# A change to a kernel

A Trainium2 kernel in Tile. Each change is traced through the code before it is run; then its result is given, and at the end why.

## The inputs

From the reference program:

~~~python
D_MODEL = 1024
BATCH = 1
SEQ = 1024
DEPTH = 2
GRID_W = 64
CTX_LEN = 256
NORM_EPS = 1e-6
GLA_HEADS = 4
GLA_DK = 64
GLA_DV = 128
GLA_KW = GLA_HEADS * GLA_DK
GLA_WIDTH = GLA_HEADS * GLA_DV
GLA_GATE_RANK = 16
GLA_TAU = 16.0
GLA_CHUNK = 64
SWA_HEADS = 8
SWA_KV_HEADS = 2
SWA_GROUP = SWA_HEADS // SWA_KV_HEADS
SWA_HD = 64
SWA_WIDTH = SWA_HEADS * SWA_HD
SWA_KVW = SWA_KV_HEADS * SWA_HD
WINDOW = 128
ATT_BLOCK = 128
ROPE_THETA = 10000.0
ROPE_AXIS_DIM = SWA_HD // 2
MIX_WIDTH = GLA_WIDTH + SWA_WIDTH
N_EXPERTS = 16
N_GROUPS = 4
EXPERTS_PER_GROUP = N_EXPERTS // N_GROUPS
TOP_K = 2
D_EXPERT = 512
MOE_BLOCK = 256
IN_SIZES = (GLA_KW, GLA_KW, GLA_WIDTH, GLA_WIDTH, GLA_GATE_RANK, GLA_GATE_RANK, SWA_WIDTH, SWA_KVW, SWA_KVW)
IN_COLS = sum(IN_SIZES)
kernel_name = 'hybrid_gla_swa_moe_dit_block'
_drawn_inputs = setup_inputs
def setup_inputs(seed: int = 0) -> dict:
    key = jax.random.key(seed)
    ks = jax.random.split(key, 24)
    f32 = jnp.float32
    D = D_MODEL
    def nrm(k, shape, s):
        return jax.random.normal(k, shape, f32) * s
    return {
        'x': nrm(ks[0], (BATCH, SEQ, D), 1.0),
        'c': nrm(ks[1], (BATCH, D), 1.0),
        'ctx': nrm(ks[2], (BATCH, CTX_LEN, D), 1.0),
        'c_ctx': nrm(ks[3], (D,), 1.0),
        'w_ada': nrm(ks[4], (DEPTH, D, 6 * D), 0.5 * D ** -0.5),
        'b_ada': nrm(ks[5], (DEPTH, 6 * D), 0.02),
        'norm1': 1.0 + nrm(ks[6], (DEPTH, D), 0.02),
        'norm2': 1.0 + nrm(ks[7], (DEPTH, D), 0.02),
        'w_in': nrm(ks[8], (DEPTH, D, IN_COLS), D ** -0.5),
        'gla_up_f': nrm(ks[9], (DEPTH, GLA_GATE_RANK, GLA_KW), GLA_GATE_RANK ** -0.5),
        'gla_bias_f': nrm(ks[10], (DEPTH, GLA_KW), 0.1),
        'gla_up_b': nrm(ks[11], (DEPTH, GLA_GATE_RANK, GLA_KW), GLA_GATE_RANK ** -0.5),
        'gla_bias_b': nrm(ks[12], (DEPTH, GLA_KW), 0.1),
        'gla_norm': 1.0 + nrm(ks[13], (DEPTH, GLA_WIDTH), 0.02),
        'swa_sink': nrm(ks[14], (DEPTH, SWA_HEADS), 1.0),
        'w_out': nrm(ks[15], (DEPTH, MIX_WIDTH, D), MIX_WIDTH ** -0.5),
        'w_router': nrm(ks[16], (D, N_EXPERTS), D ** -0.5),
        'b_router': nrm(ks[17], (N_EXPERTS,), 0.01),
        'w_gate': nrm(ks[18], (DEPTH, N_EXPERTS, D, D_EXPERT), D ** -0.5),
        'w_up': nrm(ks[19], (DEPTH, N_EXPERTS, D, D_EXPERT), D ** -0.5),
        'w_down': nrm(ks[20], (DEPTH, N_EXPERTS, D_EXPERT, D), D_EXPERT ** -0.5),
        'final_norm': 1.0 + nrm(ks[21], (D,), 0.02),
    }
def setup_inputs(seed=0):
    import zlib
    import numpy as np
    out = dict(_drawn_inputs(seed))
    spreads = {}
    factors = {'gla_norm': 3.634, 'swa_sink': 8.0, 'final_norm': 2.749}
    for name, (base, spread) in spreads.items():
        noise = np.random.default_rng([zlib.crc32(name.encode()), seed]).standard_normal(out[name].shape)
        drawn = base * np.exp(spread * noise) if base else spread * noise
        out[name] = jnp.asarray(drawn.astype(out[name].dtype))
    for name, factor in factors.items():
        out[name] = (out[name] * factor).astype(out[name].dtype)
    return out
~~~

## The kernel

This version passes the check below. Parts that the changes do not touch are left out, as marked.

~~~python
from contextlib import ExitStack
import numpy as np
import concourse.bacc as bacc
import concourse.bass as bass
import concourse.tile as tile
from concourse import mybir
from concourse.bass import ds
from concourse.bass_utils import run_bass_kernel_spmd
from concourse.masks import make_identity
F32 = mybir.dt.float32
F16 = mybir.dt.float16
BF16 = mybir.dt.bfloat16
I32 = mybir.dt.int32
AF = mybir.ActivationFunctionType
OP = mybir.AluOpType
# ... lines 16 to 18 left out
D = 1024
# ... lines 20 to 22 left out
DEPTH = 2
NLAT = 8
NT = 10
KD = 8
# ... lines 27 to 35 left out
NE = 16
# ... lines 37 to 40 left out
W_UP = 1024.0
A_UP = 32.0
DOWN = 2.0 ** -15
# ... lines 44 to 57 left out
def body(tc, x, c, ctx, c_ctx, w_ada, b_ada, norm1, norm2, w_in, gla_up_f, gla_bias_f, gla_up_b,
# ... lines 59 to 61 left out
    PE, V, S, G = nc.tensor, nc.vector, nc.scalar, nc.gpsimd
    dma = nc.sync.dma_start
# ... lines 64 to 69 left out
    pool = lambda name, bufs=1, **k: tc.tile_pool(name=name, bufs=bufs, reuse_waits="tile", **k)
    K = root.enter_context(pool("const"))
    dr = root.enter_context(pool("dram", space=DRAM))
    small = root.enter_context(pool("small", 3))
    gx = root.enter_context(pool("gx", 2))
    cur = {"phase": ""}
    def psum(st, **tags):
        for tag, (banks, bufs) in tags.items():
            cur["ps_" + tag] = st.enter_context(pool(f"ps_{tag}_{cur['phase']}", bufs, space=PSUM)), banks
    def ps_tile(tag):
        p, banks = cur["ps_" + tag]
        return p.tile([128, 512 * banks], F32, name="ps_" + tag)
    def tp_tile():
        return cur["ps_tp"][0].tile([128, 8, 128], F16, name="ps_tp")
    idh = K.tile([128, 128], F16, name="idh")
    make_identity(nc, idh)
    idf = K.tile([128, 128], F32, name="idf")
    make_identity(nc, idf)
    idb = K.tile([128, 128], BF16, name="idb")
    make_identity(nc, idb)
    def selmask(name, dt, base_val, fill, pattern, cm, base=0):
        t = K.tile([128, 128], dt, name=name)
# ... lines 92 to 98 left out
    for i in range(DEPTH):
        sk8.append(K.tile([128, 2, SH], F32, name=f"sk8{i}"))
        dma(sk8[i][:, 0], bcast(swa_sink[i], SH))
        V.tensor_scalar(sk8[i][:, 1], sk8[i][:, 0], -1.0, None, op0=OP.mult)
    one = K.tile([128, 1], F16, name="one")
    G.memset(one, 1.0)
    ones = one.to_broadcast([128, 128])
    mhalf = K.tile([128, 16], F32, name="mhalf")
    G.memset(mhalf, -0.5)
    posd = K.tile([128, 4], F32, name="posd")
    for j in range(4):
        G.memset(posd[:, j:j + 1], 4.0 - j)
    ebase = K.tile([128, NE], F32, name="ebase")
    G.iota(ebase, pattern=[[CAP, NE]], base=0, channel_multiplier=0, allow_small_or_imprecise_dtypes=True)
    x1dr = [dr.tile([TOK + 128, D], F32, name=f"x1dr{i}") for i in range(DEPTH)]
    h2dr = dr.tile([TOK, 2 * D], F16, name="h2dr")
    idxdr = [dr.tile([NE * CAP, 16], I32, name=f"idxdr{i}") for i in range(DEPTH)]
    moddr = dr.tile([DEPTH * 8, D], F32, name="moddr")
# ... lines 117 to 122 left out
    cur["phase"] = "init"
    psum(su, mm=(1, 2), tp=(1, 2))
    K0 = su.enter_context(pool("k0"))
    crow = K0.tile([16, 128], F32, name="crow")
    dma(crow[0:8], c.rearrange("o (k p) -> (o k) p", p=128))
    dma(crow[8:16], c_ctx.rearrange("(k p) -> k p", p=128))
    cact = K0.tile([16, 128], F32, name="cact")
    S.activation(cact, crow, AF.Silu)
    cps = ps_tile("mm")
    PE.transpose(cps[:, 0:16], cact, idf[0:16, 0:16])
    nrow = K0.tile([16, 128], F32, name="nrow")
    dma(nrow, norm1.rearrange("i (k p) -> (i k) p", p=128))
    PE.transpose(cps[:, 16:32], nrow, idf[0:16, 0:16])
    n1T = K.tile([128, DEPTH, KD], F32, name="n1T")
    V.tensor_copy(n1T.rearrange("p i k -> p (i k)"), cps[:, 16:32])
    cT = K.tile([128, KD, 32], F32, name="cT")
# ... lines 139 to 141 left out
    def raw_tile():
        cur["n"] = (cur.get("n", 0) + 1) % len(cur["raw"])
        return cur["raw"][cur["n"]].tile([128, 2048], F32, name="raw")
    def ada_load(i, j, k, src=None):
        r = src.tile([128, 2048], F32, name="raw", bufs=1) if src else raw_tile()
        dma(r, w_ada[i, k * 128:(k + 1) * 128, j * 2048:(j + 1) * 2048])
        return r
    def ada_mm(ps, k, r, start, stop, pin=lambda q: q):
        for g in range(4):
            pin(PE.matmul(ps[32 * g:32 * g + 32], cT[:, k, :], r[:, g * 512:(g + 1) * 512], start=start, stop=stop,
# ... lines 152 to 154 left out
        m = ap.tile([128, 512], F32, name="adam")
        dma(m, bass.AP(tensor=b_ada.tensor, offset=b_ada[i, j * 2048:].offset, ap=[[512, 4], [0, 32], [1, 512]]))
        return m
    def ada_end(i, j, m, ps_fn):
        if j == 0:
            ps = ps_fn().rearrange("p (c g r) -> p c g r", c=4, g=4)
            for q in range(4):
                PE.transpose(ps[:, q].rearrange("p g r -> p (g r)"), m[:, q * 128:(q + 1) * 128], idf)
            modT[i] = K.tile([128, 4, 4, 2], F32, name="modT")
            V.tensor_scalar(modT[i][:, :, 0:2], ps[:, :, 0:2, 0:2], A_UP, None, op0=OP.mult)
            nT = n1T[:, i].rearrange("p (h c) -> p c h", h=2)
            for v in range(2):
                V.scalar_tensor_tensor(modT[i][:, :, 2:4, v], ps[:, :, 2:4, v], 1.0, nT, op0=OP.add, op1=OP.mult)
            return
        for v in range(2):
            r0 = 8 * i + 4 * v + 2 * j - 2
            dma(moddr[r0:r0 + 2].rearrange("q (h c) -> (q h) c", h=2), m.rearrange("(g v) c -> v g c", v=32)[v])
    def ada_steps(i, js, ap, ps_fn, n, pin=lambda q: q, src=None):
        todo = [(j, k) for j in js for k in range(0, KD, n)]
# ... lines 174 to 177 left out
        while todo:
            j, k = todo.pop(0)
# ... lines 180 to 184 left out
            if k + n == KD:
# ... lines 186 to 191 left out
    def expert_loads(i, raws):
        def load(n, top=NE - 1, eng=nc.sync):
# ... lines 194 to 205 left out
    def load_mod(i, v, q):
        t = cur["mod"].tile([128, D], F32, name="mod")
        dma(t, bcast(moddr[8 * i + 4 * v + q - 2], D))
        return t
    def rms_scale(ss, n, up, eps=EPS):
        k = ss.shape[1]
        v = small.tile([128, 16], F32, name="rs_v")
        V.tensor_scalar(v[:, :k], ss, 1.0 / (n * up * up), eps / (up * up), op0=OP.mult, op1=OP.add)
        r = small.tile([128, 16], F32, name="rs_r")
        G.tensor_tensor(r[:, :k], v[:, :k], mhalf[:, :k], OP.pow)
        return r[:, :k]
    def modnorm(p, xt, A, B, nb):
        h = p.tile([128, D], F32, name="lnh", bufs=nb)
        ss = small.tile([128, 1], F32, name="ln_ss")
        S.activation(h, xt, AF.Square, accum_out=ss)
# ... lines 221 to 227 stand in the diff
            PE.transpose(ps[:, k], src[:, k * 128:(k + 1) * 128], idh)
        if eng is S:
            S.copy(dst, ps)
        else:
            V.tensor_copy(dst, ps)
    def split(hi, lo, raw, scale, pin=lambda q: q):
        pin(S.mul(hi, raw, scale))
        pin(V.scalar_tensor_tensor(lo, raw, scale, hi, op0=OP.mult, op1=OP.subtract))
    def load_w(pool_, i, cols):
        n = sum(b - a for a, b in cols)
        r = raw_tile()
        rv = r[:, 0:KD * n].rearrange("p (k c) -> p k c", k=KD)
# ... lines 240 to 243 left out
        def ready():
            wh = pool_.tile([128, KD, n], F16, name="wh")
            wl = pool_.tile([128, KD, n], F16, name="wl")
            split(wh, wl, rv, W_UP, tc.keep_in_program_order)
            return wh, wl
        return ready
    def fills(p):
        per = NE * CAP // 128
        zi = p.tile([128, per, 16], I32, name="zi", bufs=1)
        zr = p.tile([128, per], I32, name="zr", bufs=1)
        G.memset(zi, 0)
        G.iota(zr, pattern=[[1, per]], base=0, channel_multiplier=per)
        V.tensor_single_scalar(zr, zr, 127, op=OP.bitwise_and)
        V.tensor_scalar(zi[:, :, 1], zr, TOK, None, op0=OP.add)
        z0 = p.tile([128, D], F32, name="xt")
# ... lines 259 to 262 left out
    NPASS = ((0, 0), (0, 1), (1, 0))
    def attention(i, last, xs_tile):
# ... lines 265 to 267 left out
        cur["phase"] = f"att{i}"
        st = ExitStack()
        st2 = ExitStack()
        psum(st, mm=(1, 2), tp=(1, 1), pz=(1, 1), pk=(1, 1), pq=(1, 1), su=(2, 1))
        hp = st2.enter_context(pool(f"hT{i}", side="right"))
        hT = hp.tile([128, 2, KD, TOK], F16, name="hT")
        zT = hp.tile([96, TOK], F16, name="zT")
        wp = st2.enter_context(pool(f"w{i}", 4 if last else 3, side="right"))
        cur["raw"] = [gx]
        tp32_tile = lambda: cur["ps_tp"][0].tile([128, 4, 128], F32, name="ps_tp")
        def proj_tok(ps, t, w, c0, n):
            for a, (sh, sw) in enumerate([(p, k) for k in range(KD) for p in NPASS]):
                PE.matmul(ps, hT[:, sh[0], sw, t * 128:(t + 1) * 128], w[sh[1]][:, sw, c0:c0 + n],
                          start=a == 0, stop=a == 23)
        def proj_tr(ps, w, c0, n, t0, nt):
            for a, (sh, sw) in enumerate([(p, k) for k in range(KD) for p in NPASS]):
                PE.matmul(ps, w[sh[1]][:, sw, c0:c0 + n], hT[:, sh[0], sw, t0:t0 + nt],
# ... lines 285 to 289 left out
        def proj_units(w, tiles, post):
            late = None
            for t in tiles:
                ps = ps_tile("mm")
                for u in range(2):
                    proj_tok(ps[:, u * 256:(u + 1) * 256], t + u, w, 0, 256)
                    if u:
# ... lines 297 to 299 left out
                        if not cur["hold"]:
# ... lines 301 to 310 left out
        cur["hold"] = True
        def fill(n=1):
            while n and fillers:
                n -= 1
                while fillers and next(fillers[0], 1) == 1:
                    fillers.pop(0)
        gt = st.enter_context(pool(f"gt{i}", 2))
        gs = st.enter_context(pool(f"gs{i}", 2))
        scanm = gt.tile([128, 256], F32, name="scanm", bufs=1)
# ... lines 320 to 322 left out
        def decay(p):
            ab = [[gt.tile([128, TOK], F32, name="g" + x_) for x_ in "am"] for _ in range(2)]
            for t0, n, c0 in groups:
                for d in range(2):
                    a, m = ab[d]
                    pz = ps_tile("pz")
                    PE.matmul(pz[:, :n], wup[i][:, d, 128 * p:128 * p + 128], zT[:, t0:t0 + n], start=True, stop=True)
                    bias = gbias[i][:, d, p:p + 1]
                    S.activation(a[:, t0:t0 + n], pz[:, :n], AF.Abs, bias=bias)
                    V.tensor_scalar(m[:, t0:t0 + n], pz[:, :n], bias, 0.0, op0=OP.add, op1=OP.min)
                    yield
            pin = tc.keep_in_program_order
            for a, m in ab:
                S.activation(a, a, AF.Exp, scale=-DOWN)
                yield
            for a, m in ab:
                pin(S.activation(a, a, AF.Ln, bias=1.0))
                V.scalar_tensor_tensor(m, m, DOWN, a, op0=OP.mult, op1=OP.subtract)
# ... lines 341 to 343 left out
            for d, (a, m) in enumerate(ab):
                b = gt.tile([128, TOK], F32, name="gb")
                rev = slice(None, None, -1) if d else slice(None)
                for o in range(0, TOK, 256):
                    V.tensor_tensor_scan(b[:, o:o + 256][:, rev], scanm, m[:, o:o + 256][:, rev], 0.0, OP.mult, OP.add)
                end = 0 if d else CHUNK - 1
                yield
                V.tensor_sub(ch(m), ch(b)[:, :, end:end + 1].to_broadcast([128, NCH, CHUNK]), ch(b))
# ... lines 352 to 354 left out
                S.copy(dec[:, d, 0:4], ch(b)[:, NCH - 4:NCH, end])
                S.copy(dec[:, d, 4:NCH], ch(b)[:, 0:NCH - 4, end])
# ... lines 357 to 361 left out
        if i == 0:
            adp = st.enter_context(pool(f"ada{i}"))
            ada = ada_steps(0, (1, 2), adp, lambda: ps_tile("pz"), 1, tc.keep_in_program_order, adp)
        with pool(f"ln{i}", 4) as lp, pool(f"gz{i}", 2) as gz:
# ... lines 366 to 371 left out
            def ln_pre(t):
                xts, dgs = [], []
                for u in range(2):
                    xt = xs_tile(t + u, lp)
# ... lines 376 to 382 left out
            def ln(t, xts, dgs):
# ... lines 384 to 386 left out
                for b, ps in enumerate(banks):
# ... lines 388 to 401 left out
                    hs = hT[:, :, 2 * b:2 * b + 2, t * 128:(t + 2) * 128]
# ... lines 403 to 473 left out
        def gla_local(p, w, wv, mid):
            v32 = gk.tile([128, NT, 256], F32, name="v32")
            qin = gk.tile([128, 2, TOK], F32, name="qin")
            A = gk.tile([128, NT, 2, 128], F32, name="A")
# ... lines 478 to 503 left out
            def T(gi):
# ... lines 505 to 541 left out
            F, B = St
# ... lines 543 to 595 left out
        def gla_out(p, parts, side):
# ... lines 597 to 599 left out
            for n, tl in enumerate(([8, 9], [6, 7], [4, 5], [2, 3], [0, 1])):
# ... lines 601 to 607 left out
                po = ps_tile("su")
                pov = po.rearrange("p (h t c) -> p h t c", h=2, t=4)
                for u, t in enumerate(tl):
                    for h in range(2):
                        mms = [(pov[:, h, u], A[:, t, h], v32[:, t, 128 * h:128 * h + 128])]
                        for par in range(2):
                            cidx = (t - 8) * 2 + par if t >= 8 else 4 + 2 * t + par
                            cols = slice(t * 128 + 64 * par, t * 128 + 64 * par + 64)
                            hs = slice(64 * h, 64 * h + 64)
# ... lines 617 to 644 left out
                gT = gs.tile([128, 2, 4, 128], F16, name="qt")
# ... lines 646 to 658 left out
        def kv_post(t, ps):
# ... lines 660 to 667 left out
            for u in range(2):
                k32 = gs.tile([128, 256], F32, name="q32")[:, 0:128]
                if t < NLAT:
                    k2 = gs.tile([128, 256], F32, name="q2", bufs=1)[:, 0:128]
                    rope_op(k32, k2, pv[:, u, 0:128], t + u, 2)
                else:
                    S.mul(k32, pv[:, u, 0:128], A_UP * DOWN)
                src = k32.rearrange("p (g d) -> p g d", g=2)[:, :, None].to_broadcast([128, 2, 2, 64])
                S.copy(kd[:, u, 0], src)
                V.tensor_sub(kd[:, u, 1], src, kd[:, u, 0])
            def late():
                pt = tp_tile()
                for u in range(2):
                    for q in range(4):
                        PE.transpose(pt[:, 4 * u + q], kd[:, u, q // 2, q % 2].rearrange("p a b -> p (a b)"), idh)
                qt = gs.tile([128, 8, 128], F16, name="qt")
                S.copy(qt, pt)
# ... lines 685 to 687 left out
        def q_post(g):
            def post(t, ps):
                qd = gs.tile([128, 2, 4, 2, 64], F16, name="qd", bufs=1)
                for u in range(2):
                    q32 = gs.tile([128, 256], F32, name="q32")
                    if t < NLAT:
                        q2 = gs.tile([128, 256], F32, name="q2", bufs=1)
                        rope_op(q32, q2, ps[:, u * 256:(u + 1) * 256], t + u, 4)
                    else:
                        S.mul(q32, ps[:, u * 256:(u + 1) * 256], A_UP * DOWN)
                    src = q32.rearrange("p (j d) -> p j d", j=4)
                    S.copy(qd[:, u, :, 0], src)
                    V.tensor_sub(qd[:, u, :, 1], src, qd[:, u, :, 0])
                def late():
                    pt = tp_tile()
                    for u in range(2):
                        for j in range(4):
                            PE.transpose(pt[:, 4 * u + j], qd[:, u, j].rearrange("p a b -> p (a b)"), idh)
                    qt = gs.tile([128, 8, 128], F16, name="qt")
                    S.copy(qt, pt)
# ... lines 708 to 712 left out
        cur["hold"] = False
# ... lines 714 to 744 left out
    def mix_and_route(i, last, x_src, qtiles, rm, lay):
        T = len(qtiles)
        NVAR = NVARS[i]
        cur["phase"] = f"mix{i}"
        ex = lay.enter_context(pool(f"rawe{i}", 2))
        st = ExitStack()
        psum(st, sc=(2, 2), tp=(1, 2), po=(1, 1), wo=(1, 1))
        kv = st.enter_context(pool(f"kv{i}", side="right"))
        sp = st.enter_context(pool(f"sp{i}", 2, side="right"))
        kT = kv.tile([128, 2, 2, TOK], F16, name="kT")
        vsw = kv.tile([128, 2, NT, 128], F16, name="vsw")
        wop = st.enter_context(pool(f"wo{i}"))
        wo = [wop.tile([128, KD, D], F16, name=f"wo{hl}") for hl in range(2)]
        cur["raw"] = [gx, ex]
        order = list(range(NLAT))
        if not last:
            order[3:3] = [8, 9]
        qts = {order[0]: sp.tile([128, 2, 4, 128], F16, name="qt")}
        for n, t in enumerate([8, 9] + list(range(NLAT))):
            dma(kT.rearrange("p a b c -> p (a b) c")[:, :, t * 128:(t + 1) * 128], kdr[t])
            if n == 3:
                dma(qts[order[0]].rearrange("p a b c -> p a (b c)"), qdr[order[0]])
        for t in [8, 9] + list(range(NLAT)):
            dma(vsw[:, :, t], vdr[t])
        def wo_load(q):
# ... lines 770 to 772 left out
            else:
                for g in range(2):
                    r0 = 512 + 256 * g + 128 * (q - 2)
                    dma(r[64 * g:64 * g + 64], w_out[i, r0:r0 + 128].rearrange("(k p) c -> p k c", p=64))
            return r
        def wo_split(q):
            split(wo[0][:, 2 * q:2 * q + 2], wo[1][:, 2 * q:2 * q + 2], wraw[q], W_UP)
        wraw = [wo_load(q) for q in range(4)]
        skv = sk8[i].rearrange("p s (g j) -> p s j g", g=2)
        cur["mod"] = st.enter_context(pool(f"modd{i}", 6))
        mods = {}
        xp = st.enter_context(pool(f"xp{i}", 2))
        n2b = xp.tile([128, D], F32, name="lnh", bufs=1)
        dma(n2b, bcast(norm2[i], D))
        for v in ((0, 1) if not last else (0,)):
            mods[v] = [load_mod(i, v, q) for q in (2, 4, 3)]
        Sg = rm.tile([128, NT, NE], F32, name="Sg")
        qscale = HD ** -0.5 / (A_UP * A_UP)
        TS = {}
        def start(t):
            qt = qts.get(t)
            if not qt:
                qt = sp.tile([128, 2, 4, 128], F16, name="qt")
                dma(qt.rearrange("p a b c -> p a (b c)"), qdr[t])
            blocks = [8, 9] + ([] if t >= 8 else [u for u in (t - 1, t, t + 1) if 0 <= u < NLAT])
            nb = len(blocks)
            runs = []
            for b, u in enumerate(blocks):
                if runs and b % 4 and runs[-1][1] + runs[-1][2] == u * 128:
                    runs[-1][2] += 128
                else:
                    runs.append([b * 128, u * 128, 128])
            xt = xp.tile([128, D], F32, name="xt")
            dma(xt, x_src(t))
            mg = xp.tile([128, 2, 2, 2, 128], F16, name="mg")
# ... lines 808 to 816 stand in the diff
            for g in range(2):
                ql = z["qt"][:, g, j]
                for o0, k0, n in z["runs"]:
                    ml = [(o0 + a - k0, mask_l if a < t * 128 else mask_r) for a in ((t - 1) * 128, (t + 1) * 128)
                          if k0 <= a < k0 + n and k0 < SEQ and t < NLAT]
                    PE.matmul(ps[g][:, o0:o0 + n], ql, kT[:, 0, g, k0:k0 + n], start=True, stop=False,
                              skip_group_check=True)
                    PE.matmul(ps[g][:, o0:o0 + n], ql, kT[:, 1, g, k0:k0 + n], start=False, stop=not ml,
                              skip_group_check=True)
                    for a, (mo, mk) in enumerate(ml):
                        PE.matmul(ps[g][:, mo:mo + 128], idb, mk, start=False, stop=a == len(ml) - 1,
                                  skip_group_check=True)
            z["ps"] = ps
        def softmax(t, j):
            z = TS[t]
# ... lines 832 to 841 left out
            P = sp.tile([128, 1280], F32, name="P", bufs=3)[:, :2 * w]
# ... lines 843 to 851 left out
        def trans(t, j, part):
            z = TS[t]
            P = z["P"][j]
            n2 = 2 * z["nb"]
            if j == 0 and part == 0:
                z["PT"] = sp.tile([128, 10, 2, 4, 128], F16, name="PT")
            for b0 in range(4 * part, min(n2, 4 * part + 4), 4):
                n = min(4, n2 - b0)
                tp = ps_tile("tp")
                for b in range(n):
                    PE.transpose(tp[:, 128 * b:128 * b + 128], P[:, (b0 + b) * 128:(b0 + b + 1) * 128], idf)
                v = tp[:, :128 * n].rearrange("p (b c) -> p b c", c=128)
                S.mul(z["PT"][:, b0:b0 + n, 0, j], v, P_UP)
                V.scalar_tensor_tensor(z["PT"][:, b0:b0 + n, 1, j], v, P_UP, z["PT"][:, b0:b0 + n, 0, j],
                                       op0=OP.mult, op1=OP.subtract)
        def pv(t, part):
            z = TS[t]
            if part == 0:
                z["po"] = ps_tile("po")
            po = z["po"]
            seq = [(b, p) for b in range(z["nb"]) for p in NPASS]
            cut = len(seq) // 2
            for a, (b, p) in enumerate(seq):
                if (a >= cut) == part:
                    for g in range(2):
                        PE.matmul(po[64 * g:64 * g + 64], vsw[:, p[1], z["blocks"][b], 64 * g:64 * g + 64],
                                  z["PT"][:, g * z["nb"] + b, p[0]].rearrange("p j c -> p (j c)"),
                                  start=a == 0, stop=a == len(seq) - 1, skip_group_check=True)
# ... lines 880 to 886 stand in the diff
                for g in range(2):
                    PE.matmul(lb[64 * g:64 * g + 64, j * 128:(j + 1) * 128], z["l"][:, j, g:g + 1].to_broadcast([128, 64]),
                              idf, start=True, stop=True)
            V.tensor_tensor(m32, m32, lb, OP.mult)
            S.copy(mx[:, 0], m32)
            V.tensor_sub(mx[:, 1], m32, mx[:, 0])
            z["mx"] = mx
# ... lines 894 to 900 stand in the diff
                if kc < 4:
# ... lines 902 to 943 stand in the diff
        dest = rm.tile([128, NT, 2], I32, name="dest")
        wts = rm.tile([128, NT, 2], F32, name="wts")
        rp = st.enter_context(pool(f"rp{i}", 1))
        scat = []
        def route(tl):
            n = len(tl)
            t0 = tl[0]
            s = Sg[:, t0:t0 + n]
            yield 0
            S.activation(s, s, AF.Exp, scale=-1.0)
            V.tensor_scalar(s, s, 1.0, None, op0=OP.add)
            V.reciprocal(s, s)
            def tt(nm_, k=NE, dt=F32):
                return rp.tile([128, 4, k], dt, name=nm_)[:, :n]
            g4 = lambda a: a.rearrange("p n (g e) -> p (n g) e", g=4)
            bc4 = lambda a: a.rearrange("p n g -> p (n g)")[:, :, None].to_broadcast([128, 4 * n, 4])
            pb = posd[:, None].to_broadcast([128, 4 * n, 4])
            sb = tt("sb")
            V.tensor_tensor(sb, s, brt[:, None].to_broadcast([128, n, NE]), OP.add)
            def first_max(src, nm_):
# ... lines 964 to 967 left out
                V.tensor_tensor(g4(o), g4(o), pb, OP.mult)
# ... lines 969 to 976 left out
            V.scalar_tensor_tensor(sb2, o1, NEG, sb, op0=OP.mult, op1=OP.add)
# ... lines 978 to 984 left out
            V.tensor_tensor(gq, gs_, gm_.to_broadcast([128, n, 4]), OP.is_equal)
            V.tensor_tensor(gq, gq, posd[:, None].to_broadcast([128, n, 4]), OP.mult)
            V.reduce_max(gm_[:, :, 0], gq, axis=AX.X)
            V.tensor_tensor(gq, gq, gm_.to_broadcast([128, n, 4]), OP.is_equal)
# ... lines 989 to 991 left out
            M = tt("M", NE, F16)
# ... lines 993 to 998 left out
            pk = ps_tile("po")
            pkv = pk[:, 0:n * NE]
            PE.matmul(pkv, tri, M.rearrange("p n e -> p (n e)"), start=True, stop=False)
            PE.matmul(pkv, ones, R[:, a0:a0 + n].rearrange("p n e -> p (n e)"), start=False, stop=True)
            dd = tt("dd")
            V.tensor_tensor(dd, pkv.rearrange("p (n e) -> p n e", n=n), ebase[:, None].to_broadcast([128, n, NE]), OP.add)
# ... lines 1005 to 1018 left out
            V.tensor_tensor(wts[:, t0:t0 + n], sw, tot.to_broadcast([128, n, 2]), OP.mult)
            for u in range(n):
                t = t0 + u
                tk = rp.tile([128, 2, 16], I32, name="tk", bufs=3)
# ... lines 1023 to 1033 left out
        def routed(t):
            router(t)
            if t == batches[0][-1]:
                pend.append(route(batches.pop(0)))
        def route_step(n=1):
            for _ in range(n):
                while pend and next(pend[0], 1) == 1:
                    pend.pop(0)
        ada = iter(())
        if i == 0:
            adp = st.enter_context(pool(f"adad{i}"))
            ada = ada_steps(1, (0, 1, 2), adp, lambda: ps_tile("po"), 2)
        step = lambda: next(ada, None)
        slots = [(t, j) for t in order for j in range(4)]
        def slot(n, *items):
            live = 0 <= n - 2 < len(slots)
            if n < len(slots):
                scores(*slots[n])
            for f in items:
                if f == "x":
                    if n < len(slots):
                        softmax(*slots[n])
                elif isinstance(f, int):
                    if live:
                        trans(*slots[n - 2], f)
                elif f is not None:
                    f()
            route_step()
        with tc.manual_schedule(engines={mybir.EngineType.PE}):
            start(order[0])
            for a in range(T + 1):
# ... lines 1065 to 1075 stand in the diff
                    for _ in ada:
                        pass
                    raws = [gx.tile([128, 2048], F32, name="raw") for _ in range(2)]
                    raws += [ex.tile([128, 2048], F32, name="raw") for _ in range(2)]
# ... lines 1080 to 1105 stand in the diff
        pc = ps_tile("po")
        PE.matmul(pc[:, 0:NE], ones, R[:, T], start=True, stop=True)
        cnt = rm.tile([128, NE], I32, name="cnt")
        V.tensor_copy(cnt, pc[:, 0:NE])
        top = rm.tile([1, 1], I32, name="top")
        V.reduce_max(top, pc[0:1, 0:NE], axis=AX.X)
        var = rm.tile([1, NE], I32, name="var")
        vt = rp.tile([1, 2, NE], F32, name="vt")
        for a, lim in enumerate(NVAR[:-1]):
            V.tensor_scalar(vt[:, 1 if a else 0], pc[0:1, 0:NE], float(lim), None, op0=OP.is_gt)
            if a:
# ... lines 1117 to 1120 left out
    def moe(i, last, cnt, var, top, raws, load):
        cur["phase"] = f"moe{i}"
        st = ExitStack()
        psum(st, gu=(1, 2), tp=(1, 2), y=(1, 4))
# ... lines 1125 to 1129 left out
        if last:
            g2 = ex.tile([128, D], F32, name="g2", bufs=1)
            dma(g2, bcast(moddr[8 * i + 3], D))
        def w_tiles():
            return [[wp.tile([128, n, c_], F16, name=f"{nm}{hl}") for hl in range(2)]
                    for nm, n, c_ in (("wg", KD, FF), ("wu", KD, FF), ("wd", 4, D))]
        def weights(e, w, c_, top=NE - 1, pin=lambda q: q, eng=nc.sync):
# ... lines 1137 to 1141 left out
            split(dst[0][:, k * q:k * q + k], dst[1][:, k * q:k * q + k], r.rearrange("p (k c) -> p k c", k=k), W_UP,
                  pin)
            load(6 * e + c_ + 4, top, eng)
        xgs = [[bp.tile([128, 2 * D], F16, name=f"xg{b}{n}", bufs=1) for n in range(3)] for b in range(2)]
# ... lines 1146 to 1149 left out
        def index(row, b):
            ix = bp.tile([128, 16], I32, name=f"ix{b}", bufs=4)
# ... lines 1152 to 1165 left out
        def gates(pairs, N):
# ... lines 1167 to 1169 left out
            for b, (ix, _) in enumerate(pairs):
                M = min(128, N - 128 * b)
                if M > 0:
                    g = ex.tile([128, D], F32, name=f"g{b}", bufs=1)
                    gather(g, moddr, ix, 3, M)
                    out_.append((ix, g))
            return out_
        def to_xT(xT, xgs, parts=range(4)):
            for b, (_, xg) in enumerate(xgs):
                for hl in range(2):
                    if 2 * b + hl in parts:
                        transpose8(xT[:, hl, :, b * 128:(b + 1) * 128], xg[:, hl * D:(hl + 1) * D], (S, V)[hl & b])
        def compute(w, xT, ixs, N, fill=()):
            fill = list(fill)
            def more():
                if fill:
                    fill.pop(0)()
            wg, wu, wd = w
            hT = bp.tile([128, 2, 4, 256], F16, name="hT")
            for m in range(4):
                gu = ps_tile("gu").rearrange("p (a n) -> p a n", a=2)
                ms = slice(128 * m, 128 * m + 128)
                for a, ww in enumerate((wg, wu)):
                    n = 0
                    for k in range(KD):
                        for p in NPASS:
                            PE.matmul(gu[:, a, 0:N], ww[p[1]][:, k, ms], xT[:, p[0], k, 0:N],
# ... lines 1197 to 1199 left out
                S.activation(sg[:, 0:N], gu[:, 0, 0:N], AF.Silu, scale=DOWN)
                h32 = bp.tile([128, 256], F32, name="h32")
                V.scalar_tensor_tensor(h32[:, 0:N], gu[:, 1, 0:N], A_UP * DOWN, sg[:, 0:N], op0=OP.mult, op1=OP.mult)
                if m < 3:
                    more()
                S.copy(hT[:, 0, m, 0:N], h32[:, 0:N])
# ... lines 1206 to 1208 left out
            for b in range((N + 127) // 128):
# ... lines 1210 to 1213 left out
                py = [ps_tile("y") for _ in range(2 if nq == 1 else 1)]
                cw = 1024 // max(nq, 2)
                for m in range(4):
                    for a, p in enumerate(NPASS):
                        for q in range(1024 // cw):
                            o_ = py[q][0:M] if nq == 1 else py[0][Mp * q:Mp * q + M, 0:cw]
                            PE.matmul(o_, hT[:, p[0], m, bs], wd[p[1]][:, m, q * cw:q * cw + cw],
# ... lines 1221 to 1224 left out
                V.tensor_scalar(ws, ix.bitcast(F32)[:, 2:3], DOWN, None, op0=OP.mult)
                y = bp.tile([128, D], F32, name="y")
                for q in range(1024 // cw):
                    hs = slice(cw * q, cw * q + cw)
                    src = py[q][0:M] if nq == 1 else py[0][Mp * q:Mp * q + M, 0:cw]
                    V.scalar_tensor_tensor(y[0:M, hs], src, ws[0:M], g[0:M, hs], op0=OP.mult, op1=OP.mult)
                G.indirect_dma_start(out=acc[:], out_offset=bass.IndirectOffsetOnAxis(ap=ix[0:M, 1:2], axis=0),
                                     in_=y[0:M], in_offset=None, compute_op=OP.add)
# ... lines 1233 to 1236 left out
        def xT_tile():
            return bp.tile([128, 2, KD, 256], F16, name="xT")
# ... lines 1239 to 1247 left out
        for e in range(NE):
            nxt = e + 1 < NE
            if nxt:
                if e + 2 < NE:
# ... lines 1252 to 1255 left out
            for v in tc.Switch(ve, n=len(NVAR)):
                fill = []
                if nxt:
                    def step(c_, parts):
# ... lines 1260 to 1263 left out
                    fill = [step(c_, TPS[c_]) for c_ in range(6)]
# ... lines 1265 to 1268 left out
        with tc.If(full > NVAR[-1]):
            for e in range(NE):
# ... lines 1271 to 1278 left out
                        gather(xgs[0][0], h2dr, one[0][0], 0, 128)
                        to_xT(xT, one)
                        compute(w, xT, gates(one, 128), 128)
        st.close()
    with pool("rawa", 4) as rp_, pool("ada") as ap:
        cur["raw"] = [rp_]
        m = ada_acc(0, 0, ap)
        ps = ps_tile("mm")
        for k in range(KD):
            ada_mm(ps, k, ada_load(0, 0, k), k == 0, k == KD - 1)
        V.tensor_add(m, m, ps)
# ... lines 1290 to 1300 stand in the diff
        G.memset(wup_raw, 0.0)
        dma(wup_raw[0:16, 0], gla_up_f[i])
        dma(wup_raw[16:32, 1], gla_up_b[i])
        wup.append(K.tile([96, 2, 256], F16, name=f"wup{i}"))
        for a in range(2):
            S.mul(wup[i][32 * a:32 * a + 32], wup_raw, W_UP)
        V.scalar_tensor_tensor(wup[i][64:96], wup_raw, W_UP, wup[i][0:32], op0=OP.mult, op1=OP.subtract)
        gbias.append(K.tile([128, 2, 2], F32, name=f"gbias{i}"))
        dma(gbias[i][:, 0], gla_bias_f[i].rearrange("(a p) -> p a", p=128))
        dma(gbias[i][:, 1], gla_bias_b[i].rearrange("(a p) -> p a", p=128))
        V.tensor_scalar(gbias[i], gbias[i], 1.0 / DOWN, None, op0=OP.mult)
    brt = K.tile([128, NE], F32, name="brt")
    dma(brt, bcast(b_router, NE))
    su.close()
    for i in range(DEPTH):
# ... lines 1316 to 1324 left out
        def xs_tile(t, lp):
            xt = lp.tile([128, D], F32, name="xt")
            dma(xt, x_src(t))
            return xt
        with tc.manual_schedule(engines={mybir.EngineType.PE}):
# ... lines 1330 to 1333 left out
    with pool("fin", 3) as fp:
        fn = fp.tile([128, D], F32, name="fn", bufs=1)
        dma(fn, bcast(final_norm, D))
        for t in range(NLAT):
            xt = fp.tile([128, D], F32, name="xt")
            dma(xt, x1dr[1][t * 128:(t + 1) * 128])
            o = fp.tile([128, D], F32, name="fo")
            ss = small.tile([128, 1], F32, name="ln_ss")
            S.activation(o, xt, AF.Square, accum_out=ss)
            r = rms_scale(ss, D, 1.0)
            V.scalar_tensor_tensor(o, xt, r, fn, op0=OP.mult, op1=OP.mult)
            dma(out[t * 128:(t + 1) * 128], o)
    root.close()
NAMES = ("x", "c", "ctx", "c_ctx", "w_ada", "b_ada", "norm1", "norm2", "w_in", "gla_up_f", "gla_bias_f", "gla_up_b",
         "gla_bias_b", "gla_norm", "swa_sink", "w_out", "w_router", "b_router", "w_gate", "w_up", "w_down",
# ... lines 1349 to 1367 left out
~~~

## The check

Each version is built for the chip and then run in the instruction-level simulator with its race detector on. The run must end, and the outputs must be finite and agree with the reference within bounds. A version can fail by a data race, a semaphore race, a deadlock, NaN or inf, wrong values, a read of memory that it has not written, or a refusal by the build. The simulator fills memory that was never written with NaN and refuses most reads of bytes that still belong to an earlier tile. Tile gives a tile its slot at its first write; tiles of one tag take their slots in the order in which the code first writes them, while other ready work may be reordered; a deadlock over slots is found when the kernel is built. The race detector takes semaphore waits and drains, with what follows from them, as order. Queue order serves between TensorE's matmuls and transposes, except in the row-tile case below; on another engine it does not order a compute instruction's write after an earlier compute instruction's read, whatever the distance. It also counts as data races, when nothing orders them, two engines on one PSUM bank and 32-partition quadrant, reads included; two matmuls from different row tiles of one tiling mode into one bank and quadrant; and two Pool instructions in which different Q7 cores both read or both write the same 16 partitions, the cores being counted from each operand's start partition. A wait on an engine's compute instruction covers its earlier compute instructions. Most reads of SBUF or PSUM bytes last written under another tensor's name are refused, padding included.

## Change 1, to the kernel above

~~~diff
--- before.py
+++ after.py
@@ -221,7 +221,7 @@
         r = rms_scale(ss, D, A_UP)
         V.scalar_tensor_tensor(h, xt, r, A, op0=OP.mult, op1=OP.mult)
         V.scalar_tensor_tensor(h, B, A_UP, h, op0=OP.mult, op1=OP.add)
-        return h
+        return h, r
     def transpose8(dst, src, eng):
         ps = tp_tile()
         for k in range(8):
@@ -808,9 +808,33 @@
             for p in range(2):
                 dma(mg[:, p], mixdr[t, p].rearrange("p (a b) c -> p a b c", a=2))
             TS[t] = dict(qt=qt, blocks=blocks, nb=nb, runs=runs, P={}, xt=xt, mg=mg)
+        nv = len(mods)
+        mtmp = xp.tile([128, 512], F32, name="tm", bufs=1)
+        mrow = mtmp[0:8 + 16 * nv, 0:128]
+        dma(mrow[0:8], norm2[i].rearrange("(k p) -> k p", p=128))
+        for v in range(nv):
+            r0 = 8 * i + 4 * v + 1
+            dma(mrow[8 + 16 * v:24 + 16 * v], moddr[r0:r0 + 2].rearrange("q (k p) -> (q k) p", p=128))
+        wrA = xp.tile([128, nv, KD, NE], F32, name="wrA", bufs=1)
+        wrB = xp.tile([128, nv, NE], F32, name="wrB", bufs=1)
         def scale_mods():
             for m in mods.values():
                 V.scalar_tensor_tensor(m[1], m[1], 1.0, n2b, op0=OP.add, op1=OP.mult)
+            ps = ps_tile("po")
+            nr = 8 + 16 * nv
+            PE.transpose(ps[:, 0:nr], mrow, idf[0:nr, 0:nr])
+            mc = mtmp[:, 128:168]
+            V.tensor_copy(mc[:, 0:nr], ps[:, 0:nr])
+            for v in range(nv):
+                sh, sc = (mc[:, 8 + 16 * v + 8 * q:16 + 16 * v + 8 * q] for q in range(2))
+                V.scalar_tensor_tensor(sc, sc, 1.0, mc[:, 0:8], op0=OP.add, op1=OP.mult)
+                V.scalar_tensor_tensor(wrA[:, v], wr, 1.0 / A_UP, sc[:, :, None].to_broadcast([128, KD, NE]),
+                                       op0=OP.mult, op1=OP.mult)
+                pb = ps_tile("po")
+                for k in range(KD):
+                    PE.matmul(pb[:, 0:NE], sh[:, k:k + 1].to_broadcast([128, 128]), wr[:, k], start=k == 0,
+                              stop=k == KD - 1)
+                V.tensor_copy(wrB[:, v], pb[:, 0:NE])
         def scores(t, j):
             z = TS[t]
             ps = [ps_tile("sc") for _ in range(2)]
@@ -880,7 +904,7 @@
             if part == 0:
                 return
             mx = sp.tile([128, 2, 512], F16, name="mx", bufs=1)
-            m32 = sp.tile([128, 512], F32, name="m32", bufs=1)
+            m32 = xp.tile([128, 512], F32, name="tm", bufs=1)
             S.mul(m32, po, 1.0 / P_UP)
             lb = ps_tile("tp")
             for j in range(4):
@@ -894,7 +918,8 @@
         def wout(t, half, part):
             z = TS[t]
             if part[0] == 0:
-                z["wo"] = ps_tile("wo")
+                z["wo", half] = ps_tile("wo") if not half or t != order[-1] else ps_tile("sc")[:, 0:512]
+            po = z["wo", half]
             hs = slice(half * 512, half * 512 + 512)
             for n in range(*part):
                 kc, p = n // 3, NPASS[n % 3]
@@ -902,42 +927,39 @@
                     l_ = z["mg"][:, kc // 2, p[0], kc % 2]
                 else:
                     l_ = z["mx"][:, p[0], (kc - 4) * 128:(kc - 3) * 128]
-                PE.matmul(z["wo"], l_, wo[p[1]][:, kc, hs], start=n == 0, stop=n == 23)
+                PE.matmul(po, l_, wo[p[1]][:, kc, hs], start=n == 0, stop=n == 23)
             if part[1] == 24:
                 g1 = mods[1 if t >= 8 else 0][0]
                 tm = xp.tile([128, 512], F32, name="tm", bufs=1)
-                V.scalar_tensor_tensor(tm, z["wo"], DOWN, g1[:, hs], op0=OP.mult, op1=OP.mult)
+                V.scalar_tensor_tensor(tm, po, DOWN, g1[:, hs], op0=OP.mult, op1=OP.mult)
                 V.tensor_add(z["xt"][:, hs], z["xt"][:, hs], tm)
         def norm2_rows(t):
             z = TS[t]
             _, A2, B2 = mods[1 if t >= 8 else 0]
             dma(x1dr[i][t * 128:(t + 1) * 128], z["xt"])
             hp = xp.tile([128, 2, D], F16, name="hp", bufs=1)
-            h = modnorm(xp, z["xt"], A2, B2, 1)
+            h, z["r"] = modnorm(xp, z["xt"], A2, B2, 1)
             S.copy(hp[:, 0], h)
             V.tensor_sub(hp[:, 1], h, hp[:, 0])
             dma(h2dr[t * 128:(t + 1) * 128], hp.rearrange("p a b -> p (a b)"))
-            z["hp"] = hp
-        def h2_part(t, hl):
+        def x1_part(t, half):
             z = TS[t]
-            if hl == 0:
-                z["h2T"] = xp.tile([128, 2, KD, 128], F16, name="h2T", bufs=1)
-            ps = cur["ps_tp"][0].tile([128, 8, 128], F16, name="ps_tp")
-            for k in range(8):
-                PE.transpose(ps[:, k], z["hp"][:, hl, k * 128:(k + 1) * 128], idh)
-            if hl:
-                V.tensor_copy(z["h2T"][:, hl], ps)
+            if half == 0:
+                z["x1T"] = xp.tile([128, KD, 128], F32, name="x1T", bufs=1)
+            ps = ps_tile("tp").rearrange("p (k c) -> p k c", k=4)
+            for k in range(4):
+                PE.transpose(ps[:, k], z["xt"][:, (4 * half + k) * 128:(4 * half + k + 1) * 128], idf)
+            if half:
+                V.tensor_copy(z["x1T"][:, 4:8], ps)
             else:
-                S.copy(z["h2T"][:, hl], ps)
+                S.copy(z["x1T"][:, 0:4], ps)
         def router(t):
-            h2T = TS.pop(t)["h2T"]
+            z = TS.pop(t)
+            v = 1 if t >= 8 else 0
             pr = ps_tile("po")
-            n = 0
             for k in range(KD):
-                for p in NPASS:
-                    PE.matmul(pr[:, 0:NE], h2T[:, p[0], k], wr[:, p[1], k], start=n == 0, stop=n == 23)
-                    n += 1
-            S.mul(Sg[:, t], pr[:, 0:NE], DOWN)
+                PE.matmul(pr[:, 0:NE], z["x1T"][:, k], wrA[:, v, k], start=k == 0, stop=k == KD - 1)
+            V.scalar_tensor_tensor(Sg[:, t], pr[:, 0:NE], z["r"], wrB[:, v], op0=OP.mult, op1=OP.add)
         R = rm.tile([128, NT + 1, NE], F16, name="R")
         V.memset(R[:, 0], 0.0)
         pos_of = {t: a for a, t in enumerate(order)}
@@ -1065,11 +1087,10 @@
                 wq = [(lambda q=q: wo_split(q)) if a == (0, 1, 1, 1)[q] else None for q in range(4)]
                 u = order[a - 1] if a else None
                 v = order[a - 2] if a > 1 else None
-                w = order[a - 3] if a > 2 else None
                 on = lambda t, f: f if t is not None else None
                 h1 = lambda n: on(v, lambda: wout(v, 1, (n, n + 8)))
-                slot(4 * a, on(w, lambda: h2_part(w, 1)), 0, "x", h1(0), 1, h1(8), 2, h1(16),
-                     on(v, lambda: norm2_rows(v)), on(w, lambda: routed(w)), wq[1])
+                slot(4 * a, on(v, lambda: x1_part(v, 0)), 0, "x", h1(0), 1, h1(8), 2, h1(16),
+                     on(v, lambda: norm2_rows(v)), wq[1])
                 if a + 1 < T:
                     start(order[a + 1])
                 if a == T:
@@ -1080,26 +1101,26 @@
                     load = expert_loads(i, raws)
                     for c_ in range(4):
                         load(c_)
-                slot(4 * a + 1, 0, 1, "x", on(u, lambda: wout(u, 0, (0, 12))), 2, step, wq[2])
+                slot(4 * a + 1, 0, 1, "x", on(u, lambda: wout(u, 0, (0, 12))), 2, on(v, lambda: x1_part(v, 1)), step,
+                     wq[2])
                 slot(4 * a + 2, 0, "x", on(u, lambda: pv(u, 0)), 1, on(u, lambda: pv(u, 1)), 2, wq[3], wq[0],
-                     scale_mods if a == 1 else None)
-                slot(4 * a + 3, 0, 1, "x", on(u, lambda: wout(u, 0, (12, 24))), on(v, lambda: h2_part(v, 0)), 2,
+                     scale_mods if a == 1 else None, on(v, lambda: routed(v)))
+                if a == T:
+                    wout(u, 1, (0, 12))
+                slot(4 * a + 3, 0, 1, "x", on(u, lambda: wout(u, 0, (12, 24))), 2,
                      step if a % 3 == 1 else None)
-            u, v = order[-1], order[-2]
-            wout(u, 1, (0, 8))
-            h2_part(v, 1)
-            wout(u, 1, (8, 16))
-            routed(v)
-            wout(u, 1, (16, 24))
-            norm2_rows(u)
+            u = order[-1]
+            wout(u, 1, (12, 18))
+            x1_part(u, 0)
+            wout(u, 1, (18, 24))
             while pend:
                 r = next(pend[0], 1)
                 if r == 1:
                     pend.pop(0)
                 if r == 2:
                     break
-            h2_part(u, 0)
-            h2_part(u, 1)
+            norm2_rows(u)
+            x1_part(u, 1)
             route_step(20)
             routed(u)
             route_step(20)
@@ -1290,11 +1311,8 @@
         ada_end(0, 0, m, lambda: ps_tile("mm"))
     rtab = K.tile([128, NLAT, 96], F32, name="rtab")
     dma(rtab, rope)
-    wr_raw = K0.tile([128, KD, NE], F32, name="wr_raw")
-    dma(wr_raw, w_router.rearrange("(k p) e -> p k e", p=128))
-    wr = K.tile([128, 2, KD, NE], F16, name="wr")
-    S.mul(wr[:, 0], wr_raw, W_UP)
-    V.scalar_tensor_tensor(wr[:, 1], wr_raw, W_UP, wr[:, 0], op0=OP.mult, op1=OP.subtract)
+    wr = K.tile([128, KD, NE], F32, name="wr")
+    dma(wr, w_router.rearrange("(k p) e -> p k e", p=128))
     wup, gbias = [], []
     for i in range(DEPTH):
         wup_raw = K0.tile([32, 2, 256], F32, name=f"wup_raw{i}")
~~~

### Trace

1. The hunks, in order.
- `modnorm` also returns `r` (pool `small`, tag `rs_r`, 3 slots).
- New `mtmp` (tag `tm`, pool `xp`, `bufs=1`), DMAs into `mrow`, new `wrA`, `wrB`; `scale_mods` gains a transpose, matmuls on tag `po`, and Vector work on `mc`.
- `m32` moves from `sp` tag `m32` to `xp` tag `tm`.
- `wout` keeps one PSUM tile per half; the last tile's half 1 takes tag `sc`.
- `h2_part` becomes `x1_part` (fp32 transposes of `xt`, tag `tp`, `x1T`); `router` is fp32 and reads `z["r"]`, `wrA`, `wrB`.
- The schedule moves `x1_part`, `routed`, drops `w`; the tail is reordered.
- `wr` becomes fp32 [128, 8, 16], loaded directly.

2. Tag `tm`, one slot. Does `m32` or `tm` need the slot while `mtmp` still has readers to come? `mtmp` is first written by `dma(mrow[0:8], ...)` before the loop; its last readers are in `scale_mods`. At a=0, u and v are None, so no `pv` or `wout` runs. At a=1, slot 5 runs `wout(u, 0, (0, 12))`; `part[1]` is 12, so no `tm`. Slot 6 lists `pv(u, 0)`, `pv(u, 1)`, `wq[3]`, `wq[0]`, then `scale_mods`. So `pv(order[0], 1)` allocates `m32` under tag `tm` and issues `S.mul(m32, po, 1.0 / P_UP)` before `scale_mods` is traced. That write needs the only `tm` slot, so it waits for all readers of `mtmp`.

3. What do the readers of `mtmp` wait for? The first is `PE.transpose(ps[:, 0:nr], mrow, ...)` with `ps = ps_tile("po")`. The pool is `po=(1, 1)`: one slot. The earlier `po` tile is `z["po"]` from `pv(u, 0)`, first written in slot 6 ahead of `ps`, and tiles of one tag are first written in code order. `z["po"]` is released only after its reader `S.mul(m32, po, ...)`. The chain: `S.mul(m32)` waits for the release of `mtmp`; that waits for the transpose of `mrow`; the transpose waits for the `po` slot; the slot waits for `S.mul(m32)`. The cycle closes on two one-slot tags.

4. A second cycle needs no `po`. The loop stands under `tc.manual_schedule(engines={PE})`, and in `pv` part 1 the matmuls into `lb = ps_tile("tp")` precede the transpose of `mrow` in code. These do not depend on `m32`, so they complete; the following `wout(u, 0, (12, 24))` comes after `scale_mods`. Corrected: PE order adds no second cycle, and the slot cycle of step 3 stands alone. No reordering breaks it, since both edges are slot waits within a tag, and no printed line gives either tag a second slot. It holds in layer 0 already (T=10, a=1).

5. Is `moddr` written before the `mrow` loads? For i=0, r0 = 1 (v=0) and 5 (v=1), rows 1–2 and 5–6. `ada_end` writes rows `8i+4v+2j-2`: j=1 gives 0–1 and 4–5, j=2 gives 2–3 and 6–7, both run in `attention` of layer 0. For i=1, rows 9–10 come from `ada_steps(1, (0, 1, 2))`, drained by `for _ in ada` in layer 0. `load_mod` with q=3 gives row +1 (shift), q=4 row +2 (scale); `sh` is q=0 at row r0, `sc` row r0+1. The rows match.

6. Written bytes of `mtmp`. nv=2 gives nr=40: `mrow` is partitions 0–39, columns 0–127, all written by three DMAs (0:8, 8:24, 24:40). `mc = mtmp[:, 128:168]` holds 40 columns, written by `V.tensor_copy(mc[:, 0:nr], ...)` on 128 partitions before reads at 8–23 and 24–39. For nv=1, nr=24 and reads reach column 23. Every read is covered.

7. Router arithmetic. Old logits: h = x·r·A2 + A_UP·B2 with `rms_scale(ss, D, A_UP)` giving r = 32/rms, times `wr`·1024, times 2^-15; 32·1024 = 2^15, so logits = (x/rms·A2 + B2)·W. New: `wrA` = wr/32·(1+scale)·norm2, `pr`·r = (x/rms·A2)·W, plus `wrB` = shift·W. The broadcast `sh[:, k:k+1]` as lhsT gives every output partition Σ_p sh[p,k]·wr[p,k,e], the layout `(k p) e -> p k e` matching `(q k) p`. Both forms agree.

8. Lifetime of `z["r"]`. Written in `norm2_rows(v)` at slot 4a, read in `routed(v)` at slot 4a+2 of the same trip; one `rs_r` tile per trip against 3 slots. The `router` instruction has one PSUM tensor input `pr`, an SBUF pointer scalar and `wrB` from partition 0; the Trainium skill, PSUM — Partial Sum Buffer, allows VectorE one tensor input from PSUM, and that is met.

9. `x1_part(v, 0)` now opens slot 4a, before `h1`. It reads `xt` columns 0–511, finished by `wout(u, 0, (12, 24))` in slot 4(a−1)+3. `x1_part(v, 1)` at slot 4a+1 reads 512–1023 after `h1(16)` added them. With `xt` at 2 slots, `start(order[a+1])` after slot 4a needs v's slot, whose last reader is now `x1_part(v, 1)` in slot 4a+1; that transpose does not depend on the new `xt` load. The `mg` loads that follow are needed only a trip later. No cycle there. `wrA` is written at a=1, first read at a=2.

10. `x1T`, one slot: written at slots 4a and 4a+1, read by `router` at 4a+2, next written at 4a+4. The fp32 transposes fill one `tp` bank, 4×128 columns, and the old `ps_tp` tag size (2 KiB) is unchanged.

11. Tail. At a=T, `wout(u, 1, (0, 12))` takes `ps_tile("sc")[:, 0:512]` while half 0 is open in the `wo` bank; separate banks keep both groups' bits. No `scores` runs at n ≥ 4T, so an `sc` slot is free after the last `softmax`, whose reading lines are left out. Half 1 resumes at 12, 18 and stops at 23. `tm` tiles follow one another, each read before the next.

12. Space. `h2T` (4096 B) becomes `x1T` (4096 B), `m32` (2048 B) goes, `wrA` adds 1024 B and `wrB` 128 B; `wr` stays 512 B. The phase shrinks.

13. Weighing. Values, indices and tail close. The cycle of step 3 between tag `tm` and tag `po` holds on every schedule at a=1 of layer 0, and a deadlock over slots is found at build, before anything runs. The expected result is a deadlock reported by the build.

Verdict before the run: it deadlocks (chance of passing: 7 in 100).

### Result

The version deadlocked.

~~~text
DeadlockException: Deadlock detected!
Tile tk_7463 (needed by I-7464, InstIota from kernel.py::1045) is waiting for a slot of tag 'tk' (without tag= or offset=, a tile's tag is its name) of pool 'rp0' (bufs=3); all of that tag's slots are held by tk_6635, tk_6645, tk_6655.
Tile xt_4781 (needed by I-4782, InstDMACopy from kernel.py::806) is waiting for a slot of tag 'xt' (without tag= or offset=, a tile's tag is its name) of pool 'xp0' (bufs=2); all of that tag's slots are held by xt_4585, xt_4617.
Tile mg_4783 (needed by I-4784, InstDMACopy from kernel.py::809) is waiting for a slot of tag 'mg' (without tag= or offset=, a tile's tag is its name) of pool 'xp0' (bufs=2); all of that tag's slots are held by mg_4587, mg_4619.
Tile tm_4930 (needed by I-4931, InstActivation from kernel.py::908) is waiting for a slot of tag 'tm' (without tag= or offset=, a tile's tag is its name) of pool 'xp0' (bufs=1); all of that tag's slots are held by tm_4567.
Tile qt_5158 (needed by I-5159, InstDMACopy from kernel.py::796) is waiting for a slot of tag 'qt' (without tag= or offset=, a tile's tag is its name) of pool 'sp0' (bufs=2); all of that tag's slots are held by qt_4615, qt_4779.
Tile raw_5242 (needed by I-5243, InstDMACopy from kernel.py::147) is waiting for a slot of tag 'raw' (without tag= or offset=, a tile's tag is its name) of pool 'rawe0' (bufs=2); all of that tag's slots are held by raw_4852, raw_5054.
Tile raw_5244 (needed by I-5245, InstDMACopy from kernel.py::147) is waiting for a slot of tag 'raw' (without tag= or offset=, a tile's tag is its name) of pool 'gx' (bufs=2); all of that tag's slots are held by raw_4854, raw_5056.
Tile adam_5840 (needed by I-5841, InstDMACopy from kernel.py::156) is waiting for a slot of tag 'adam' (without tag= or offset=, a tile's tag is its name) of pool 'adad0' (bufs=1); all of that tag's slots are held by adam_4650.
[cut]
~~~

## Trying a fix

Step 3 found this fault. In the message `tm_4930`, needed by the activation at line 908, is `m32` waiting for the one `tm` slot, held by `tm_4567`, which is `mtmp`. The `po` line is not among those printed; the message is cut. `mtmp` needs a slot of its own.

~~~diff
--- before.py
+++ after.py
@@ -810,5 +810,5 @@
             TS[t] = dict(qt=qt, blocks=blocks, nb=nb, runs=runs, P={}, xt=xt, mg=mg)
         nv = len(mods)
-        mtmp = xp.tile([128, 512], F32, name="tm", bufs=1)
+        mtmp = xp.tile([128, 168], F32, name="mtmp", bufs=1)
         mrow = mtmp[0:8 + 16 * nv, 0:128]
         dma(mrow[0:8], norm2[i].rearrange("(k p) -> k p", p=128))
~~~

`m32` then finds `tm` free, `S.mul` releases `po`, and the transpose of `mrow` can follow. 168 columns hold `mrow` and the 40 of `mc`. The new tag costs 672 B; with `wrA` and `wrB` that is 1824 B, against 2048 B freed by the old `m32`, so space should hold. The risk left is a fault the deadlock hid: a later slot wait in the moved schedule or tail, or a routing choice altered by the fp32 logits. Chance of passing: 83 in 100.

The patched version passed the check.

The pass confirms that a separate tag for `mtmp` ends the deadlock and that nothing it hid fails the check, though the patched version was not run on a chip. The patch cures the fault and adds no order. It gives up the slot shared with `m32`, for 672 B. Tracing `scale_mods` ahead of `pv(u, 0)` might be another place to mend. No run tested the fp32 router or the new tail alone.

## Why change 1 failed

The deciding rule is the check's: a tile gets its slot at its first write, and tiles of one tag are first written in code order. Before the change `m32` had its own tag in `sp`, and `scale_mods` used neither a `tm` nor a `po` tile, so neither slot wait existed.

On a chip. The build stops while the instructions are being ordered, so no program exists and nothing reaches a chip.

The trace in hindsight. Steps 2 and 3 decided it, and both hold.

Step 8 is false in "one `rs_r` tile per trip": `norm2_rows(v)` runs only when v is set, so trips a=0 and a=1 allocate none, and a=2 to a=T allocate one each.

Step 9 is false in "needs v's slot": with two `xt` slots, `start(order[a + 1])` needs the slot of `order[a - 1]`, which is u, and its last reader `x1_part(u, 1)` runs in the next trip, in slot 4(a+1)+1. The `mg` tile of that `start` is first read two trips later, not one, when `order[a + 1]` has become u.

Step 11 rested on left-out `softmax` lines for the free `sc` slot. The patched version keeps the `wout` tail, the `x1_part` order and the fp32 router unchanged, and its pass fits the conclusions of steps 5 to 12, though it does not prove each statement in them.

To carry over. When a change puts a long-lived tile under a `bufs=1` tag that loop code also allocates, find its last reader in trace order. If another tile of that tag is first written before that reader, that write waits for the readers left. This is no fault in itself: `start(order[a + 1])` waits in this way for `x1_part(u, 1)`, and the patched version passes. It is a deadlock when one of those readers waits in turn, directly or through others, for the waiting write, for example by data, by a kept engine order, by the order of first writes within a tag, or, as here, by a slot whose holder the waiting instruction has still to read.
